# A change to a kernel

A Trainium2 kernel in Tile for eight cores. Each change is traced through the code before it is run; then its result is given, and at the end why.

## The inputs

From the reference program:

~~~python
D_MODEL = 1024
BATCH = 1
SEQ = 2048
DEPTH = 1
CTX_LEN = 256
GRID_W = 64
HG_HEADS = 8
HG_HEAD_DIM = 128
HG_WIDTH = HG_HEADS * HG_HEAD_DIM
CONV_GROUPS = 8
CONV_WIDTH = 1024
CONV_K = 3
MIX_WIDTH = HG_WIDTH + CONV_WIDTH
HG_COLS = 5 * HG_WIDTH
CONV_COLS = 4 * CONV_WIDTH
IN_COLS = HG_COLS + CONV_COLS
CHUNK = 64
EPS = 1e-6
kernel_name = 'hymba_hgrn2_shortconv_prefix_dit'
_drawn_inputs = setup_float32
def setup_float32(seed: int = 0) -> dict:
    key = jax.random.key(0)
    ks = jax.random.split(key, 13)
    f32 = jnp.float32
    x = jax.random.normal(ks[0], (BATCH, SEQ, D_MODEL), f32)
    c = jax.random.normal(ks[1], (BATCH, D_MODEL), f32)
    ctx = jax.random.normal(ks[2], (BATCH, CTX_LEN, D_MODEL), f32)
    c_ctx = jax.random.normal(ks[3], (D_MODEL,), f32)
    norm_w = 1.0 + 0.02 * jax.random.normal(ks[4], (DEPTH, D_MODEL), f32)
    w_ada = 0.5 * D_MODEL ** -0.5 * jax.random.normal(ks[5], (DEPTH, D_MODEL, 3 * D_MODEL), f32)
    b_ada = 0.02 * jax.random.normal(ks[6], (DEPTH, 3 * D_MODEL), f32)
    w_in = D_MODEL ** -0.5 * jax.random.normal(ks[7], (DEPTH, D_MODEL, IN_COLS), f32)
    hg_lb_logits = 0.1 * jax.random.normal(ks[8], (2, DEPTH + 1, HG_WIDTH), f32)
    hg_onorm_w = 1.0 + 0.02 * jax.random.normal(ks[9], (DEPTH, HG_HEAD_DIM), f32)
    conv_w = CONV_K ** -0.5 * jax.random.normal(ks[10], (DEPTH, CONV_K, CONV_WIDTH), f32)
    w_out = MIX_WIDTH ** -0.5 * jax.random.normal(ks[11], (DEPTH, MIX_WIDTH, D_MODEL), f32)
    final_norm_w = 1.0 + 0.02 * jax.random.normal(ks[12], (D_MODEL,), f32)
    return {'x': x, 'c': c, 'ctx': ctx, 'c_ctx': c_ctx, 'norm_w': norm_w, 'w_ada': w_ada,
            'b_ada': b_ada, 'w_in': w_in, 'hg_lb_logits': hg_lb_logits, 'hg_onorm_w': hg_onorm_w,
            'conv_w': conv_w, 'w_out': w_out, 'final_norm_w': final_norm_w}
def setup_float32(seed=0):
    import zlib
    import numpy as np
    out = dict(_drawn_inputs(seed))
    spreads = {}
    factors = {'ctx': 64.0,
     'c_ctx': 64.0,
     'norm_w': 6.53,
     'b_ada': 2.905,
     'hg_lb_logits': 33.684,
     'hg_onorm_w': 64.0,
     'final_norm_w': 8.357}
    for name, (base, spread) in spreads.items():
        noise = np.random.default_rng([zlib.crc32(name.encode()), seed]).standard_normal(out[name].shape)
        drawn = base * np.exp(spread * noise) if base else spread * noise
        out[name] = __import__('jax').numpy.asarray(drawn.astype(out[name].dtype))
    for name, factor in factors.items():
        out[name] = (out[name] * factor).astype(out[name].dtype)
    return out
def setup_inputs():
    return {k: jnp.asarray(v).astype(jnp.bfloat16) for k, v in setup_float32(0).items()}
~~~

## The kernel

This version passes the check below.

~~~python
from concourse import mybir
import concourse.bass as bass
from concourse.masks import make_identity
from concourse.libnrt import (
    PhysicalAddress,
    get_dma_mask_from_physical,
    logical_to_physical_core_id,
)
BF = mybir.dt.bfloat16
F32 = mybir.dt.float32
I32 = mybir.dt.int32
U16 = mybir.dt.uint16
A = mybir.AluOpType
AF = mybir.ActivationFunctionType
EPS = 1e-6
MESH = ("core_a", "core_b", "hbm")
GROUPS = [list(range(8))]
def input_shard_spec():
    return {
        "w_ada": (None, None, MESH),
        "b_ada": (None, MESH),
        "hg_lb_logits": (None, None, MESH),
        "conv_w": (None, None, MESH),
    }
def kernel(tc, ins, outs):
    nc = tc.nc
    out = outs[0]
    V, G, S, PE, SY = nc.vector, nc.gpsimd, nc.scalar, nc.tensor, nc.sync
    pid = SY.partition_id()
    with (
        tc.sbuf_pool(name="cst", bufs=1) as cst,
        tc.sbuf_pool(name="wk", bufs=1) as wk,
        tc.psum_pool(name="psum", bufs=2) as pp,
    ):
        def bank(tag, name, dt=F32, n=512):
            return pp.tile([128, n], dt, name=name, tag=tag)
        S.preload_act_table_set("silu_and_others")
        crow = cst.tile([16, 128], BF, name="crow")
        brow = cst.tile([11, 128], BF, name="brow")
        rows = cst.tile([8, 128], BF, name="rows")
        xo = [cst.tile([128, 1024], BF, name=f"xo{h}", tag=f"xo{h}") for h in range(2)]
        xc = cst.tile([32, 1024], BF, name="xc", tag="xc")
        def load_x(h):
            for gg in range(2):
                SY.dma_start(out=xo[h][64 * gg:64 * gg + 64, :],
                             in_=ins["x"][0, bass.ds(pid * 64 + 512 * (2 * h + gg), 64), :])
        wada = cst.tile([128, 8, 384], BF, name="wada", tag="ycv0")
        wav = ins["w_ada"][0].rearrange("(k p) c -> p k c", p=128)
        S.dma_start(out=wada[:, 0:4], in_=wav[:, 0:4])
        load_x(0)
        SY.dma_start(out=wada[:, 4:8], in_=wav[:, 4:8])
        load_x(1)
        G.dma_start(out=crow[0:8, :], in_=ins["c"][0].rearrange("(k p) -> k p", p=128))
        G.dma_start(out=crow[8:16, :], in_=ins["c_ctx"][:].rearrange("(k p) -> k p", p=128))
        G.dma_start(out=brow[3:11, :], in_=ins["norm_w"][0].rearrange("(k p) -> k p", p=128))
        G.dma_start(out=brow[0:3, :], in_=ins["b_ada"][0].rearrange("(k p) -> k p", p=128))
        W = [cst.tile([128, 8, 128], BF, name=f"W{j}", tag=f"W{j}") for j in range(9)]
        wv = ins["w_in"][0].rearrange("(k p) (j c) -> p j k c", p=128, j=9)
        wo = [None] + [cst.tile([128, 4, 1024], BF, name=f"wo{q_}") for q_ in range(1, 4)]
        wos = cst.tile([128, 4, 4, 128], BF, name="wos", tag="ycv0")
        woc = ins["w_out"][0].rearrange("(q k p) c -> p q k c", p=128, k=4)
        def load_w(j, after=None, k0=0):
            if after is not None:
                V.tensor_copy(out=W[j][0:1, k0, 0:1], in_=after)
            return SY.dma_start(out=W[j][:, k0:], in_=wv[:, j, k0:, bass.ds(pid * 128, 128)])
        load_w(2)
        load_w(3)
        SY.dma_start(out=rows[0:4, :], in_=ins["hg_lb_logits"][:, :, :].rearrange("a b p -> (a b) p"))
        SY.dma_start(out=rows[4:7, :], in_=ins["conv_w"][0])
        SY.dma_start(out=rows[7:8, :], in_=ins["hg_onorm_w"][:, :])
        ident = cst.tile([128, 128], BF, name="ident")
        make_identity(nc, ident[:])
        ones = cst.tile([128, 128], BF, name="ones")
        V.memset(ones[:], 1.0)
        mhalf = cst.tile([128, 4], F32, name="mhalf")
        V.memset(mhalf[:], -0.5)
        eps1 = cst.tile([128, 1], F32, name="eps1")
        V.memset(eps1[:], EPS)
        ip = cst.tile([128, 32], I32, name="ip")
        it = cst.tile([128, 32], I32, name="it")
        G.iota(ip[:], pattern=[[0, 32]], base=0, channel_multiplier=1)
        G.iota(it[:], pattern=[[1, 32]], base=0, channel_multiplier=0)
        startup = tc.manual_schedule(engines={mybir.EngineType.PE, mybir.EngineType.Activation,
                                              mybir.EngineType.DVE, mybir.EngineType.Pool})
        startup.__enter__()
        warm = bank("lv", "warm")
        def keep_warm(n, rhs):
            for _ in range(n):
                PE.matmul(warm[:, 0:rhs.shape[-1]], lhsT=ones[:], rhs=rhs, start=True, stop=True)
        ssq = cst.tile([128, 3, 2], F32, name="ssq")
        rr = cst.tile([128, 3], F32, name="rr")
        junk = cst.tile([128, 1024], BF, name="junk", tag="X0")
        hs = [cst.tile([128, 8, 2, 64], BF, name=f"hs{h}", tag=f"hs{h}") for h in range(2)] + [cst.tile([128, 8, 32], BF, name="hs2")]
        hT = [cst.tile([128, 8, 512 if g < 4 else 256], BF, name=f"hT{g}", tag=f"hT{g}") for g in range(5)]
        ada = cst.tile([128, 8, 6], F32, name="ada")
        cols = cst.tile([128, 43], F32, name="cols")
        ada1 = cst.tile([128, 3, 2], F32, name="ada1")
        sc = cst.tile([128, 2, 8], BF, name="sc")
        xs = xo + [xc]
        def sumsq(h):
            n, x = (128, xo[h]) if h < 2 else (32, xc)
            w = 512 if h == 0 else 1024
            S.activation(out=junk[0:n, 0:w], in_=x[:, 0:w], func=AF.Square, scale=1.0 / 32, accum_out=ssq[0:n, h, 0:1])
            if h:
                return
            V.scalar_tensor_tensor(out=junk[0:n, 512:1024], in0=x[:, 512:1024], scalar=1.0 / 1024, in1=x[:, 512:1024],
                                   op0=A.mult, op1=A.mult, accum_out=ssq[0:n, h, 1:2])
        def rsq(h):
            n = 128 if h < 2 else 32
            sl = slice(h, h + 1)
            G.tensor_scalar(out=rr[0:n, sl], in0=ssq[0:n, h, 0:1], scalar1=ssq[0:n, h, 1:2] if h == 0 else 0.0,
                            scalar2=EPS, op0=A.add, op1=A.add)
            G.tensor_tensor(out=rr[0:n, sl], in0=rr[0:n, sl], in1=mhalf[0:n, 0:1], op=A.pow)
        def spread(h):
            n = 128 if h < 2 else 32
            dg = dgs[h] = wk.tile([128, 128], BF, name="dg", tag="dg", bufs=2)
            V.tensor_scalar(out=dg[0:n, 0:n], in0=ident[0:n, 0:n], scalar1=rr[0:n, h:h + 1], scalar2=None, op0=A.mult)
        dgs = {}
        def normalise(h):
            n = 128 if h < 2 else 32
            dg = dgs[h]
            for b in range(2):
                pt = bank("pj" if h == 0 else "cj" if h == 1 else "tp", f"pt{h}b{b}")
                for k in range(4):
                    PE.matmul(pt[:, k * n:(k + 1) * n], lhsT=xs[h][:, (4 * b + k) * 128:(4 * b + k + 1) * 128],
                              rhs=dg[0:n, 0:n], start=True, stop=True)
                o = hs[h][:, 4 * b:4 * b + 4]
                if h < 2:
                    o = o.rearrange("p k g t -> p (k g t)")
                else:
                    o = o.rearrange("p k t -> p (k t)")
                if b == 0 and h != 1:
                    V.tensor_copy(out=o, in_=pt[:, 0:4 * n])
                else:
                    S.activation(out=o, in_=pt[:, 0:4 * n], func=AF.Copy)
        def share(g):
            src = hs[g // 2][:, :, g % 2, :] if g < 4 else hs[2][:]
            if g < 2:
                return [cc.remote_dma_broadcast_einops(hT[g][:, 4 * i:4 * i + 4], src[:, 4 * i:4 * i + 4],
                                                       remote_sem=cc.sems[(g, 9 + g)[i]], repeat="R p k t -> S p k (R t)")
                        for i in range(2)]
            return cc.remote_dma_broadcast_einops(hT[g][:], src, remote_sem=cc.sems[g], repeat="R p k t -> S p k (R t)")
        def arrive(g, inc):
            if g < 2:
                for i in range(2):
                    cc.wait_inc(cc.sems[(g, 9 + g)[i]], inc[i], acquire=[hT[g][:, 4 * i:4 * i + 4]])
            else:
                cc.wait_inc(cc.sems[g], inc, acquire=[hT[g][:]])
        def modulate(g):
            v = 0 if g < 4 else 1
            for k in range(8):
                x = hT[g][:, k]
                if g == 0 and k > 6:
                    S.activation(out=x, in_=x, func=AF.Identity, scale=gs[:, v, k:k + 1], bias=sh[:, v, k:k + 1])
                else:
                    (G if g == 4 else V).tensor_scalar(out=x, in0=x, scalar1=gs[:, v, k:k + 1], scalar2=sh[:, v, k:k + 1],
                                    op0=A.mult, op1=A.add)
        acc = tc.collective(replica_groups=GROUPS, shared_outs=[ada[:]] + [t[:] for t in hT + wo[1:]], sems=11)
        cc = acc.__enter__()
        pc0 = bank("tp", "pc0", BF, 1024)
        PE.transpose(pc0[:, 0:16], crow[:, :], ident[0:16, 0:16])
        sumsq(0)
        S.activation(out=sc[:].rearrange("p a k -> p (a k)"), in_=pc0[:, 0:16], func=AF.Silu)
        rsq(0)
        pada = bank("tp", "pada")
        for b in range(3):
            for k in range(8):
                PE.matmul(pada[:, 2 * b:2 * b + 2], lhsT=wada[:, k, b * 128:(b + 1) * 128],
                          rhs=sc[:, :, k], start=(k == 0), stop=(k == 7))
        pcb = bank("lv", "pcb", BF, 1024)
        PE.transpose(pcb[:, 0:11], brow[:, :], ident[0:11, 0:11])
        spread(0)
        V.tensor_copy(out=cols[:, 32:43], in_=pcb[:, 0:11])
        V.tensor_tensor(out=ada1[:], in0=pada[:, 0:6].rearrange("p (b v) -> p b v", b=3),
                        in1=cols[:, 32:35].unsqueeze(2).broadcast_to([128, 3, 2]), op=A.add)
        inc = cc.remote_dma_broadcast_einops(
            ada[:], ada1[:].rearrange("p b v -> p (b v)"), remote_sem=cc.sems[5], repeat="R p f -> S p R f")
        sumsq(1)
        rsq(1)
        normalise(0)
        i0 = share(0)
        V.tensor_copy(out=xc[0:1, 0:1], in_=hs[0][0:1, 7, 0, 0:1])
        SY.dma_start(out=xc[:], in_=ins["ctx"][0, bass.ds(pid * 32, 32), :])
        spread(1)
        normalise(1)
        cc.wait_inc(cc.sems[5], inc, acquire=[ada[:]])
        adav = ada[:].rearrange("p r (b v) -> p v (r b)", v=2)
        gs = cst.tile([128, 2, 8], F32, name="gs")
        sh = cst.tile([128, 2, 8], F32, name="sh")
        for v in range(2):
            V.scalar_tensor_tensor(out=gs[:, v, :], in0=adav[:, v, 8:16], scalar=1.0,
                                   in1=cols[:, 35:43], op0=A.add, op1=A.mult)
            V.tensor_copy(out=sh[:, v, :], in_=adav[:, v, 0:8])
        keep_warm(2, xo[0][:, 0:512])
        i1, i2 = share(1), share(2)
        arrive(0, i0)
        modulate(0)
        load_w(0, hs[1][0:1, 7, 0, 0:1])
        pcol = bank("lv", "pcol", BF, 1024)
        PE.transpose(pcol[:, 0:8], rows[:, :], ident[0:8, 0:8])
        V.tensor_copy(out=cols[:, 24:32], in_=pcol[:, 0:8])
        fa = cst.tile([128, 2], F32, name="fa")
        fb = cst.tile([128, 2], F32, name="fb")
        dl = cst.tile([128, 2], F32, name="dl")
        lg = cols[:, 24:28].rearrange("p (a b) -> p a b", b=2)
        V.tensor_tensor(out=dl[:], in0=lg[:, :, 0], in1=lg[:, :, 1], op=A.subtract)
        S.activation(out=dl[:], in_=dl[:], func=AF.Tanh, scale=0.5)
        V.tensor_scalar(out=fb[:], in0=dl[:], scalar1=-0.25, scalar2=0.25, op0=A.mult, op1=A.add)
        V.tensor_scalar(out=fa[:], in0=dl[:], scalar1=0.25, scalar2=0.75, op0=A.mult, op1=A.add)
        i3 = share(3)
        load_w(1, hT[0][0:1, 0, 0:1])
        arrive(1, i1)
        modulate(1)
        V.tensor_scalar(out=ip[:], in0=ip[:], scalar1=31, scalar2=None, op0=A.bitwise_and)
        V.tensor_tensor(out=ip[:], in0=ip[:], in1=it[:], op=A.bitwise_xor)
        masks = cst.tile([128, 5, 32], U16, name="masks")
        for l in range(5):
            V.tensor_scalar(out=masks[:, l, :], in0=ip[:], scalar1=float(1 << l), scalar2=None, op0=A.is_ge)
        startup.__exit__(None, None, None)
        for j in (4, 7, 5, 8, 6):
            wl = load_w(j, hT[1][0:1, 0, 0:1])
        V.tensor_copy(out=wos[0:1, 0, 0, 0:1], in_=hT[1][0:1, 0, 0:1])
        for q_ in range(4):
            SY.dma_start(out=wos[:, q_], in_=woc[:, q_, :, bass.ds(pid * 128, 128)])
        fnw = {n: cst.tile([128, 1024 // n], BF, name=f"fnw{n}") for n in (2, 4)}
        with tc.issue_after(wl.ins):
            for n in (2, 4):
                for c in range(n):
                    SY.dma_start(out=fnw[n][128 // n * c:128 // n * (c + 1), :],
                                 in_=ins["final_norm_w"][1024 // n * c:1024 // n * (c + 1)].unsqueeze(0).broadcast_to([128 // n, 1024 // n]))
        gcol = cst.tile([128, 1], F32, name="gcol")
        res = {}
        xr1 = cst.tile([128, 1024], BF, name="xr1", tag="xo1")
        xr = [xr1[:, 0:512], xr1[:, 512:1024], cst.tile([128, 512], BF, name="xr2", tag="hs0")]
        with tc.issue_after(wl.ins):
            for i, p in enumerate(((2, None), (3, None), (0, 0), (0, 1))):
                nt = 2 if p[1] is None else 4
                m, w = 128 // nt, 1024 // nt
                res[p] = xr[i][:, 0:w] if i < 2 else xr[2][:, 256 * (i - 2):256 * (i - 1)]
                for c in range(nt):
                    SY.dma_start(out=res[p][m * c:m * c + m, :],
                                 in_=ins["x"][0, bass.ds(pid * 64 + 512 * p[0] + m * (p[1] or 0), m), w * c:w * c + w])
        SY.dma_start(out=gcol[:], in_=ada[:].rearrange("p r f -> p (r f)")[:, bass.ds(pid * 2 + 32, 1)])
        NCH = (8, 8, 2)
        th, T, T16, K, Q, q, VT = [], [], [], [], [], [], []
        KA = cst.tile([128, 2, 2, 128, 8], BF, name="KA", tag="KA")
        QA = cst.tile([128, 2, 2, 128, 8], BF, name="QA", tag="QA")
        for h in range(3):
            n = NCH[h]
            T.append([cst.tile([128, 2, 128 >> l, n], F32, name=f"T{h}{l}", tag=f"T{n}_{l}", bufs=2 if l == 7 else 1) for l in range(8)])
            th.append([T[h][0][:, d] for d in range(2)])
            T16.append([cst.tile([128, 2, 128 >> l, n], BF, name=f"Tb{h}{l}", tag=f"Tb{n}_{l}") for l in range(7)])
            K.append(KA[:, h] if h < 2 else cst.tile([128, 2, 128, n], BF, name="K2"))
            VT.append(cst.tile([128, n, 128], BF, name=f"VT{h}"))
            if h < 2:
                Q.append(QA[:, h])
                q.append(cst.tile([128, 128, n], BF, name=f"q{h}", tag="q", bufs=2))
        def place(g):
            return (g // 2, 4 * (g % 2), 4) if g < 4 else (2, 0, 2)
        pend, ready, turn = [], [], [0]
        def block(name, steps, evac):
            turn[0] ^= 1
            tag = ("pj", "cj")[turn[0]]
            while sum(t == tag for t, _, _ in pend) > 1:
                flush(1)
            ps = bank(tag, name)
            for u in steps(ps):
                u()
                yield
            pend.append((tag, name, lambda: evac(ps)))
        def flush(n=None):
            for _ in range(len(pend) if n is None else n):
                _, name, ev = pend.pop(0)
                ev()
                ready.append(name)
        def cols_of(j, g):
            n = 512 if g < 4 else 256
            def steps(ps):
                return [lambda k=k: PE.matmul(ps[:, 0:n], lhsT=W[j][:, k, :], rhs=hT[g][:, k, :],
                                              start=(k == 0), stop=(k == 7)) for k in range(8)]
            return steps
        def zblock(g, d):
            h, c0, n = place(g)
            def evac(ps):
                f = th[h][d][:, :, c0:c0 + n]
                S.activation(out=f.rearrange("p t c -> p c t"),
                             in_=ps[:, 0:128 * n].rearrange("p (c t) -> p c t", t=128), func=AF.Tanh, scale=0.5)
                S.activation(out=f, in_=f, func=AF.Identity, scale=fb[:, d:d + 1], bias=fa[:, d:d + 1])
            return block(f"z{g}{d}", cols_of(2 + d, g), evac)
        def qblock(g):
            h, c0, n = place(g)
            def evac(ps):
                S.activation(out=q[h][:, :, c0:c0 + n].rearrange("p t c -> p c t"),
                             in_=ps[:].rearrange("p (c t) -> p c t", t=128), func=AF.Copy)
            return block(f"q{g}", cols_of(0, g), evac)
        def vblock(g):
            h, c0, n = place(g)
            def steps(ps):
                def unit(i, k0):
                    for k in range(k0, k0 + 4):
                        PE.matmul(ps[:, i * 128:(i + 1) * 128], lhsT=hT[g][:, k, 128 * i:128 * i + 128],
                                  rhs=W[1][:, k, :], start=(k == 0), stop=(k == 7))
                return [lambda i=i, k0=k0: unit(i, k0) for i in range(n) for k0 in (0, 4)]
            def evac(ps):
                S.activation(out=VT[h][:, c0:c0 + n, :].rearrange("p c v -> p (c v)"), in_=ps[:, 0:128 * n], func=AF.Copy)
            return block(f"v{g}", steps, evac)
        def kprep(h):
            for d in range(2):
                V.tensor_scalar(out=K[h][:, d], in0=th[h][d], scalar1=-1.0, scalar2=1.0, op0=A.mult, op1=A.add)
        def tree(h, eng=None):
            for l in range(7):
                src = T[h][l][:].rearrange("p d (b e) c -> p (d b) e c", e=2)
                G.tensor_tensor(out=T[h][l + 1][:].rearrange("p d b c -> p (d b) c"),
                                in0=src[:, :, 0, :], in1=src[:, :, 1, :], op=A.mult)
                if eng is not None and l < 6:
                    eng.tensor_copy(out=T16[h][l + 1][:], in_=T[h][l + 1][:])
        def cast(h, l):
            if l > 6:
                return
            S.activation(out=T16[h][l][:], in_=T[h][l][:], func=AF.Copy)
        def scale_blocks(h, l, arr, d, e):
            n, c = NCH[h], 1 << l
            x = arr[:, :, :, :].rearrange("p m (b e i) c -> p m b e i c", e=2, i=c)
            t = T16[h][l][:].rearrange("p d (b e) c -> p d b e c", e=2)
            dT, dA = d
            nb = 64 >> l
            a = x[:, dA, :, e]
            return V.tensor_tensor(out=a, in0=a,
                            in1=t[:, dT, :, 1 - e, :].unsqueeze(2).broadcast_to([128, nb, c, n]), op=A.mult)
        def update_k(h, l):
            scale_blocks(h, l, K[h], (0, 0), 0)
            scale_blocks(h, l, K[h], (1, 1), 1)
        def update_q(h, l):
            scale_blocks(h, l, Q[h], (0, 1), 1)
            scale_blocks(h, l, Q[h], (1, 0), 0)
        def interleaved(arr, l, j, ch):
            c = 1 << l
            full = arr[:]
            pstride = full.ap[0][0]
            off = full.offset + (32 * j) * 8 + ch
            return bass.AP(full.tensor, off, [[pstride, 128], [2 * c * 8, 16 // c], [128 * 8 + c * 8, 2], [8, c]])
        def merged(arr, l):
            c = 1 << l
            full = arr[:]
            x = cst.tile([128, 8, 128], BF, name="X", tag=f"X{l % 2}")
            S.activation(
                out=x[:].rearrange("p c (b e i) -> p c b e i", e=2, i=c), func=AF.Copy,
                in_=bass.AP(full.tensor, full.offset,
                            [[full.ap[0][0], 128], [1, 8], [2 * c * 8, 64 // c], [128 * 8 + c * 8, 2], [8, c]]))
            return x
        At = []
        def intra(h, nfs):
            At.append(cst.tile([128, 8, 128], BF, name=f"At{h}"))
            at = At[h]
            D = wk.tile([128, 8, 32], BF, name="D", tag="D", bufs=2)
            kd = cst.tile([128, 8, 128], BF, name="kd", tag="xc")
            V.tensor_tensor(out=kd[:].rearrange("p c t -> p t c"), in0=K[h][:, 0], in1=K[h][:, 1], op=A.add)
            flush()
            fill(8 if h else 2)
            ps = bank("lv", f"lvd{h}")
            for ch in range(8):
                for j in range(4):
                    b = slice(32 * j, 32 * j + 32)
                    PE.matmul(ps[b, 32 * ch:32 * ch + 32], lhsT=kd[:, ch, b], rhs=q[h][:, b, ch],
                              start=True, stop=True, tile_position=(0, 32 * j))
            x = merged(K[h], 0)
            if h == 0:
                cast(h, 1)
            S.activation(out=D[:].rearrange("p c t -> p (c t)"), in_=ps[:, 0:256], func=AF.Copy)
            V.tensor_tensor(out=Q[h][:, 1], in0=q[h][:], in1=T16[h][0][:, 0], op=A.mult)
            V.tensor_tensor(out=Q[h][:, 0], in0=q[h][:], in1=T16[h][0][:, 1], op=A.mult)
            for l in range(5):
                nf = nfs[l]
                update_k(h, l)
                flush()
                if h == 0:
                    cast(h, l + 2)
                xn = merged(K[h], l + 1)
                fill(nf)
                ps = bank("lv", f"lv{l}h{h}")
                for ch in range(8):
                    for j in range(4):
                        PE.matmul(ps[32 * j:32 * j + 32, 32 * ch:32 * ch + 32], lhsT=x[:, ch, 32 * j:32 * j + 32],
                                  rhs=interleaved(Q[h], l, j, ch), start=True, stop=True, tile_position=(0, 32 * j))
                V.copy_predicated(out=D[:], mask=masks[:, l, :].unsqueeze(1).broadcast_to([128, 8, 32]),
                                  data=ps[:, 0:256].rearrange("p (c t) -> p c t", t=32))
                update_q(h, l)
                x = xn
                yield l
            for j in range(4):
                b = slice(32 * j, 32 * j + 32)
                V.tensor_copy(out=at[b, :, b], in_=D[b, :, :])
            flush()
            fill(nfs[5])
            ps = bank("lv", f"lv5h{h}")
            for ch in range(8):
                for j in range(4):
                    b = slice(32 * j, 32 * j + 32)
                    o = slice(32 * (j ^ 1), 32 * (j ^ 1) + 32)
                    PE.matmul(ps[b, 32 * ch:32 * ch + 32], lhsT=x[:, ch, b], rhs=Q[h][:, (j & 1) ^ 1, o, ch],
                              start=True, stop=True, tile_position=(0, 32 * j))
            for j in range(4):
                b = slice(32 * j, 32 * j + 32)
                o = slice(32 * (j ^ 1), 32 * (j ^ 1) + 32)
                S.activation(out=at[b, :, o], in_=ps[b, 0:256].rearrange("p (c t) -> p c t", t=32), func=AF.Copy)
            update_k(h, 5)
            x = merged(K[h], 6)
            update_q(h, 5)
            yield 5
            flush()
            fill(nfs[6])
            ps = bank("lv", f"lv6h{h}")
            for ch in range(8):
                for j in range(4):
                    b = slice(32 * j, 32 * j + 32)
                    e = j // 2
                    o = slice(64 * (1 - e), 64 * (1 - e) + 64)
                    PE.matmul(ps[b, 64 * ch:64 * ch + 64], lhsT=x[:, ch, b], rhs=Q[h][:, 1 - e, o, ch],
                              start=True, stop=True, tile_position=(0, 32 * j))
            for e in range(2):
                b = slice(64 * e, 64 * e + 64)
                o = slice(64 * (1 - e), 64 * (1 - e) + 64)
                S.activation(out=at[b, :, o], in_=ps[b, :].rearrange("p (c t) -> p c t", t=64), func=AF.Copy)
            update_k(h, 6)
            update_q(h, 6)
            yield 6
        KT = [cst.tile([128, 2, n, 128], BF, name=f"KT{h}", tag=f"KT{n}", bufs=1 if n == 2 else 2) for h, n in enumerate(NCH)]
        def ktrans(h):
            n = NCH[h]
            for d in range(2):
                ps = bank("tp", f"kt{h}{d}", BF, 1024)
                for ch in range(n):
                    PE.transpose(ps[:, ch * 128:(ch + 1) * 128], K[h][:, d, :, ch], ident[:])
                o = KT[h][:, d].rearrange("p c k -> p (c k)")
                if d == 0:
                    S.activation(out=o, in_=ps[:, 0:128 * n], func=AF.Copy)
                else:
                    V.tensor_copy(out=o, in_=ps[:, 0:128 * n])
        St = [[cst.tile([128, 8, 128], BF, name=f"St{d}{h}") for h in range(2)] for d in range(2)]
        sctx = cst.tile([128, 2, 128], BF, name="sctx")
        def state(d, c):
            return St[d][c // 8][:, c % 8, :]
        h_done = [False]
        def ubank(d, chunks):
            ps = bank(("tp", "lv" if h_done[0] else "tp")[d], f"u{d}c{chunks[0]}")
            for i, c in enumerate(chunks):
                if c == (15, 0)[d]:
                    continue
                h, ch = (2, c - 16) if c >= 16 else (c // 8, c % 8)
                PE.matmul(ps[:, 128 * i:128 * i + 128], lhsT=KT[h][:, d, ch, :], rhs=VT[h][:, ch, :], start=True, stop=True)
            return ps
        def decay(d, c):
            h, ch = (2, c - 16) if c >= 16 else (c // 8, c % 8)
            return T[h][7][:, d, 0, ch:ch + 1]
        def ctx_states():
            for d in range(2):
                order = ((16, 17), (17, 16))[d]
                ps = ubank(d, order)
                V.tensor_copy(out=sctx[:, d, :], in_=ps[:, 0:128])
                V.scalar_tensor_tensor(out=state(d, 0 if d == 0 else 15), in0=sctx[:, d, :], scalar=decay(d, order[1]),
                                       in1=ps[:, 128:256], op0=A.mult, op1=A.add)
        def chain(plan):
            banks = [ubank(d, ch) for d, ch in plan]
            for i in range(4):
                for (d, ch), ps in zip(plan, banks):
                    c = ch[i]
                    nx = c + 1 if d == 0 else c - 1
                    if 0 <= nx <= 15:
                        V.scalar_tensor_tensor(out=state(d, nx), in0=state(d, c), scalar=decay(d, c),
                                               in1=ps[:, 128 * i:128 * i + 128], op0=A.mult, op1=A.add)
        yhg = [cst.tile([128, 8, 64], BF, name=f"yhg{g}") for g in range(4)]
        ycv = [cst.tile([128, 8, 64], BF, name=f"ycv{g}", tag="ycv0" if g == 2 else f"ycv{g}") for g in range(4)]
        sg = [cst.tile([128, 512], BF, name=f"sg{g}", tag=f"sg{g}") for g in range(4)]
        def slot(y, g):
            return y[g][:]
        def byrank(a):
            return a.rearrange("p (r i) -> p r i", i=64)
        pos, rs = {}, {}
        rb = [wk.tile([128, 2, 4], BF, name=f"rb{h}") for h in range(2)]
        def outputs(g):
            h, c0 = g // 2, 4 * (g % 2)
            po = pos[g] = bank("lv", f"po{g}")
            for i in range(4):
                ch, c = c0 + i, 4 * g + i
                o = po[:, i * 128:(i + 1) * 128]
                PE.matmul(o, lhsT=VT[h][:, ch, :], rhs=At[h][:, ch, :], start=True, stop=False)
                PE.matmul(o, lhsT=state(0, c), rhs=Q[h][:, 1, :, ch], start=False, stop=False)
                PE.matmul(o, lhsT=state(1, c), rhs=Q[h][:, 0, :, ch], start=False, stop=True)
            sq = wk.tile([128, 512], BF, name="sq", tag="sq", bufs=2)
            S.activation(out=sq[:], in_=po[:], func=AF.Square)
            yield
            p2 = bank("tp", f"pss{g}")
            for i in range(4):
                PE.matmul(p2[:, i:i + 1], lhsT=sq[:, 128 * i:128 * i + 128], rhs=ones[:, 0:1], start=True, stop=True)
            r4 = wk.tile([128, 4], F32, name="r4", tag="r4", bufs=2)
            V.tensor_scalar(out=r4[:], in0=p2[:, 0:4], scalar1=1.0 / 128, scalar2=EPS, op0=A.mult, op1=A.add)
            G.tensor_tensor(out=rb[h][:, g % 2], in0=r4[:], in1=mhalf[:], op=A.pow)
            yield
        def spread_norms(h):
            dr = tc.dram_tile([128, 8], BF, name=f"dr{h}")
            rs[h] = wk.tile([128, 128, 2, 4], BF, name="rs", tag="rs", bufs=1)
            SY.dma_start(out=dr[:, :], in_=rb[h][:].rearrange("p g i -> p (g i)"))
            SY.dma_start(out=rs[h][:].rearrange("p t g i -> p (t g i)"),
                         in_=dr[:, :].flatten().unsqueeze(0).broadcast_to([128, 1024]))
        def normed(g):
            y1 = wk.tile([128, 512], BF, name="y1", tag="y1", bufs=1)
            V.scalar_tensor_tensor(out=y1[:].rearrange("p (i t) -> p i t", i=4), in0=pos[g][:].rearrange("p (i t) -> p i t", i=4),
                                   scalar=cols[:, 31:32], in1=rs[g // 2][:, :, g % 2, :].rearrange("p t i -> p i t"),
                                   op0=A.mult, op1=A.mult)
            V.tensor_tensor(out=slot(yhg, g), in0=byrank(y1[:]), in1=byrank(sg[g][:]), op=A.mult)
            send(0, g)
        up = [cst.tile([128, 8, 66], BF, name=f"up{i}") for i in range(2)]
        for u in up:
            V.memset(u[:, :, 0:1], 0.0)
            V.memset(u[:, :, 65:66], 0.0)
        def conv(g):
            cg = wk.tile([128, 512], BF, name="cg", tag="cg", bufs=2)
            sl = wk.tile([128, 512], BF, name="sl", tag="sl", bufs=2)
            u = up[g % 2]
            a = [wk.tile([128, 8, 64], BF, name=f"cva{t}", tag=f"cva{t}", bufs=1) for t in range(3)]
            def e_cg(ps):
                S.activation(out=cg[:], in_=ps[:], func=AF.Copy)
            def e_h(ps):
                V.tensor_tensor(out=u[:, :, 1:65], in0=ps[:].rearrange("p (r w) -> p r w", w=64),
                                in1=cg[:].rearrange("p (r w) -> p r w", w=64), op=A.mult)
                for t in range(2):
                    S.activation(out=a[t][:], in_=u[:, :, t:t + 64], func=AF.Copy, scale=cols[:, 28 + t:29 + t])
                V.tensor_scalar(out=a[2][:], in0=u[:, :, 2:66], scalar1=cols[:, 30:31], scalar2=None, op0=A.mult)
            def e_gate(ps):
                S.activation(out=sl[:], in_=ps[:], func=AF.Silu)
                V.tensor_tensor(out=a[0][:], in0=a[0][:], in1=a[1][:], op=A.add)
                V.tensor_tensor(out=a[0][:], in0=a[0][:], in1=a[2][:], op=A.add)
            def e_bg(ps):
                bv = wk.tile([128, 512], BF, name="bv", tag="bv", bufs=2)
                V.tensor_tensor(out=bv[:], in0=ps[:], in1=a[0][:].rearrange("p r w -> p (r w)"), op=A.mult)
                V.tensor_tensor(out=slot(ycv, g), in0=byrank(bv[:]), in1=byrank(sl[:]), op=A.mult)
                if g < 2 and not opened:
                    held.append(g)
                else:
                    send(1, g)
            for j, ev in ((7, e_cg), (5, e_h), (8, e_gate), (6, e_bg)):
                yield from block(f"c{j}g{g}", cols_of(j, g), ev)
        def gate(g):
            def evac(ps):
                S.activation(out=sg[g][:], in_=ps[:], func=AF.Silu)
            return block(f"g{g}", cols_of(4, g), evac)
        yart = [[cst.tile([128, 2, 8, 64], BF, name=f"yar{b}{h}", tag=f"W{2 * b + h}") for h in range(2)] for b in range(2)]
        yar = [[yart[b][g // 2][:, g % 2] for g in range(4)] for b in range(2)]
        incs = {}
        opened, held = [], []
        def link(b, g):
            if b == 1 and g < 2:
                return fcc, fcc.sems[4 + g]
            return ycc, ycc.sems[4 * b + g]
        def send(b, g):
            c, sem = link(b, g)
            incs[b, g] = c.remote_dma_broadcast_einops(yar[b][g][:], (yhg, ycv)[b][g][:], remote_sem=sem,
                                                       rearrange="R p S f -> S p R f")
        def recv(b, g):
            c, sem = link(b, g)
            c.wait_inc(sem, incs[b, g], acquire=[yar[b][g][:]])
        order = tc.manual_schedule(engines={mybir.EngineType.PE, mybir.EngineType.Activation,
                                            mybir.EngineType.Pool, mybir.EngineType.DVE})
        order.__enter__()
        def work():
            first = [zblock(0, 0), zblock(0, 1)]
            for _ in range(2):
                for it in first:
                    for _ in range(4):
                        next(it)
                        yield
            for it in first:
                for _ in it:
                    yield
            for g, d in ((1, 0), (1, 1), (2, 0), (2, 1)):
                yield from zblock(g, d)
            for g in (0, 1):
                yield from qblock(g)
            for g, d in ((3, 0), (3, 1)):
                yield from zblock(g, d)
            for g in (2, 3):
                yield from qblock(g)
            for d in range(2):
                yield from zblock(4, d)
            for g in (0, 1, 4, 2, 3):
                yield from vblock(g)
            for g in (2, 3, 0, 1):
                yield from gate(g)
            for g in (2, 3, 0, 1):
                yield from conv(g)
        stream = work()
        def fill(n):
            return [next(stream, "end") for _ in range(n)][-1] != "end"
        def until(name):
            while name not in ready:
                if not any(nm == name for _, nm, _ in pend):
                    next(stream, None)
                else:
                    flush()
        pcs, s2s, sent, rooted = {}, {}, [], []
        def tiles(p):
            return 2 if p[1] is None else 4
        def opart(p, b):
            g, sub = p
            nt = tiles(p)
            m, w = 128 // nt, 1024 // nt
            lo = 0 if sub is None else 32 * sub
            h, gg = g // 2, g % 2
            first = p not in pcs
            if first:
                pcs[p] = bank(("cj", "pj")[gg] if h else "lv", f"pc{g}{sub}")
            def mm(lhsT, rhs, start, stop):
                for c in range(nt):
                    PE.matmul(pcs[p][m * c:m * c + m, 0:w], lhsT=lhsT, rhs=rhs(slice(w * c, w * c + w)),
                              start=start, stop=stop, tile_position=(0, m * c))
            direct = p in res
            if first and not direct:
                mm(ident[:, 64 * gg + lo:64 * gg + lo + m], lambda cs: xo[h][:, cs], True, False)
                yield
            for r in range(8):
                mm(yar[b][g][:, r, lo:lo + m], lambda cs: wo[2 * b + r // 4][:, r % 4, cs], first and direct and r == 0, r == 7 and not first)
                yield
        def square(p):
            w = 1024 // tiles(p)
            s2 = s2s[p] = wk.tile([128, 2], F32, name="s2", tag="s2", bufs=2)
            if p in res:
                y = cst.tile([128, 512], F32, name="y", tag=("hs1", "W4")[len(sent) % 2])
                V.tensor_tensor(out=y[:, 0:w], in0=pcs[p][:, 0:w], in1=res[p], op=A.add)
                pcs[p] = y
            S.activation(out=junk2[:, 0:w], in_=pcs[p][:, 0:w], func=AF.Square, accum_out=s2[:, 0:1])
            if p == (1, 1):
                yw = s2s[p, "w"] = cst.tile([128, 256], BF, name="yw", tag="hs1")
                V.tensor_tensor(out=yw[:, 0:w], in0=pcs[p][:, 0:w], in1=fnw[tiles(p)][:], op=A.mult)
        def final(p):
            return fin[p[0]][:] if p[1] is None else fin[p[0]][:, p[1]]
        def stats(p):
            w, s2 = 1024 // tiles(p), s2s[p]
            if p[0] == 1:
                pq = bank("tp", f"pq{p[0]}{p[1]}")[:, 0:1]
                PE.matmul(pq, lhsT=fold[tiles(p)], rhs=s2[:, 0:1], start=True, stop=True)
            else:
                pq = s2[:, 0:1]
                t = cst.tile([128, 2], F32, name="s4", tag="T8_2")
                for k, m in enumerate((64, 32)[:tiles(p) // 2]):
                    for b in range(0, 128, m):
                        V.tensor_copy(out=t[b:b + m, k:k + 1], in_=s2[b ^ m:(b ^ m) + m, 0:1])
                    V.tensor_tensor(out=pq, in0=pq, in1=t[:, k:k + 1], op=A.add)
            if rooted:
                S.activation(out=s2[:, 1:2], in_=pq, func=AF.Sqrt, scale=1.0 / 1024, bias=eps1[:])
                V.reciprocal(out=s2[:, 1:2], in_=s2[:, 1:2])
            else:
                V.tensor_scalar(out=s2[:, 1:2], in0=pq, scalar1=1.0 / 1024, scalar2=EPS, op0=A.mult, op1=A.add)
                G.tensor_tensor(out=s2[:, 1:2], in0=s2[:, 1:2], in1=mhalf[:, 0:1], op=A.pow)
        def scale(p):
            w, s2 = 1024 // tiles(p), s2s[p]
            if (p, "w") in s2s:
                V.tensor_scalar(out=final(p)[:, 0, :], in0=s2s[p, "w"][:, 0:w], scalar1=s2[:, 1:2], scalar2=None, op0=A.mult)
                return
            V.scalar_tensor_tensor(out=final(p)[:, 0, :], in0=pcs[p][:, 0:w], scalar=s2[:, 1:2], in1=fnw[tiles(p)][:],
                                   op0=A.mult, op1=A.mult)
        def finish(p):
            stats(p)
            scale(p)
        def collect(p):
            g, sub = p
            nt = tiles(p)
            m = 128 // nt
            ra = fcc.sems[(2, 3, 0, 1)[g] if not sub else 6 + g]
            rb_ = fcc.sems[8] if p == (1, 1) else fcc.sems[9] if p == (3, None) else ra
            for arm in tc.SwitchCoreId([mybir.EngineType.Pool], n=128):
                r = arm.logical % 8
                base = arm.logical - r
                t = logical_to_physical_core_id(base)
                pa = PhysicalAddress.from_phys(t)
                mask = get_dma_mask_from_physical(int(arm) % 128, t)
                if r:
                    fcc.remote_dma(final(p)[:, r, :], final(p)[:, 0, :], remote_sem=ra if r < 4 else rb_, pid=pa.pnc, routing_id=pa.rid,
                                   dma_engine_mask=mask)
                else:
                    adds = [bin(get_dma_mask_from_physical(logical_to_physical_core_id(base + s), t)).count("1")
                            for s in range(1, 8)]
                    if p == (3, None):
                        fcc.wait_inc(ra, sum(adds[:3]), acquire=[final(p)[:, 0:4, :]])
                        fcc.wait_inc(rb_, sum(adds[3:]), acquire=[final(p)[:, 4:8, :]])
                    elif p != (1, 1):
                        fcc.wait_inc(ra, sum(adds), acquire=[final(p)])
                    else:
                        fcc.wait_inc(ra, sum(adds[:3]), acquire=[final(p)[:, 0:4, :]])
                        store(G, p, 2, near)
                        store(G, p, 3, near)
                        fcc.wait_inc(rb_, sum(adds[3:]), acquire=[final(p)[:, 4:8, :]])
                        store(G, p, 3, far)
            sent.append(p)
        near, far, whole = slice(0, 4), slice(4, 8), slice(0, 8)
        def store(eng, p, c, rs_):
            nt, w = tiles(p), 1024 // tiles(p)
            o = out[0, 512 * p[0]:512 * p[0] + 512, w * c:w * c + w].rearrange("(r s i) j -> s i r j", s=nt // 2, r=8)[p[1] or 0]
            eng.dma_start(out=o[:, rs_, :], in_=final(p)[128 // nt * c:128 // nt * (c + 1), rs_, :])
        def drive(it, n=None):
            k = 0
            while (n is None or k < n) and next(it, "end") != "end":
                k += 1
        until("z10")
        sumsq(2)
        rsq(2)
        arrive(2, i2)
        modulate(2)
        until("z11")
        cast(0, 0)
        kprep(0)
        tree(0)
        spread(2)
        arrive(3, i3)
        modulate(3)
        until("q0")
        normalise(2)
        i4 = share(4)
        arrive(4, i4)
        modulate(4)
        until("q1")
        started = False
        for l in intra(0, (6, 8, 8, 8, 10, 10, 12)):
            if not started and l >= 4 and "z31" in ready:
                started = True
                kprep(1)
                G.tensor_copy(out=T16[1][0][:], in_=T[1][0][:])
                tree(1, G)
        until("q3")
        assert started
        wo[0] = cst.tile([128, 4, 1024], BF, name="wo0", tag="T8_0")
        dgf = wk.tile([128, 128], BF, name="dgf")
        gbc = cst.tile([128, 128], BF, name="gbc")
        for l in intra(1, (8,) * 7):
            if l == 0:
                until("z41")
                kprep(2)
                cast(2, 0)
                tree(2, G)
                ktrans(0)
            if l == 1:
                V.tensor_scalar(out=dgf[:], in0=ident[:], scalar1=gcol[:, 0:1], scalar2=None, op0=A.mult)
                for k in range(2):
                    update_k(2, k)
            if l == 2:
                pg = bank("tp", "pg")
                PE.matmul(pg[:, 0:128], lhsT=ones[:], rhs=dgf[:], start=True, stop=True)
                S.activation(out=gbc[:], in_=pg[:, 0:128], func=AF.Copy)
                for k in range(2, 5):
                    update_k(2, k)
            if l == 3:
                for k in range(5, 7):
                    update_k(2, k)
                V.tensor_tensor(out=wos[:].rearrange("p q k c -> p (q k) c"), in0=wos[:].rearrange("p q k c -> p (q k) c"),
                                in1=gbc[:].unsqueeze(1).broadcast_to([128, 16, 128]), op=A.mult)
                iw = [cc.remote_dma_broadcast_einops(wo[q_][:], wos[:, q_], remote_sem=cc.sems[5 + q_],
                                                     repeat="R p k c -> S p k (R c)") for q_ in (1, 2, 3)]
                for q_ in (1, 2, 3):
                    cc.wait_inc(cc.sems[5 + q_], iw[q_ - 1], acquire=[wo[q_][:]])
            if l == 4:
                ktrans(2)
                until("v3")
            if l == 5:
                ctx_states()
            if l == 6:
                chain([(0, (0, 1, 2, 3))])
        flush()
        fill(9)
        flush()
        acc.__exit__(None, None, None)
        ybl = tc.collective(replica_groups=GROUPS, shared_outs=[yart[0][0][:], yart[0][1][:], yart[1][1][:], wo[0][:]], sems=9)
        ycc = ybl.__enter__()
        iw0 = ycc.remote_dma_broadcast_einops(wo[0][:], wos[:, 0], remote_sem=ycc.sems[8], repeat="R p k c -> S p k (R c)")
        ktrans(1)
        fill(8)
        flush()
        chain([(0, (4, 5, 6, 7))])
        fill(4)
        h_done[0] = True
        chain([(1, (15, 14, 13, 12)), (0, (8, 9, 10, 11))])
        flush()
        fill(6)
        chain([(1, (11, 10, 9, 8)), (0, (12, 13, 14, 15))])
        flush()
        fill(6)
        fill(4)
        h_done[0] = False
        def rest():
            for c in ((7, 6, 5, 4), (3, 2, 1, 0)):
                chain([(1, c)])
                yield
        def run(gens, nf):
            gens = list(gens)
            while gens:
                for it in list(gens):
                    if next(it, "end") == "end":
                        gens.remove(it)
                        continue
                    flush()
                    fill(nf)
        until("g1")
        run([outputs(2), outputs(3), rest()], 4)
        spread_norms(1)
        fill(22)
        flush()
        normed(2)
        flush()
        fill(2)
        normed(3)
        run([outputs(0), outputs(1)], 3)
        spread_norms(0)
        ycc.wait_inc(ycc.sems[8], iw0, acquire=[wo[0][:]])
        foldt = cst.tile([128, 2, 128], F32, name="fold", tag="X0")
        fold = {2: foldt[:, 0], 4: foldt[:, 1]}
        junk2 = cst.tile([128, 512], BF, name="junk2", tag="X1")
        for c in range(2):
            V.tensor_copy(out=fold[2][:, 64 * c:64 * c + 64], in_=ident[:, 0:64])
            V.tensor_tensor(out=fold[2][:, 64 * c:64 * c + 64], in0=fold[2][:, 64 * c:64 * c + 64], in1=ident[:, 64:128], op=A.add)
        for c in range(4):
            V.tensor_tensor(out=fold[4][:, 32 * c:32 * c + 32], in0=fold[2][:, 0:32], in1=fold[2][:, 32:64], op=A.add)
        until("c6g3")
        fill(11)
        flush()
        assert "c8g1" in ready
        S.preload_act_table_set("sqrt_and_others")
        rooted.append(1)
        for b in (0, 1):
            recv(b, 2)
            drive(opart((2, None), b))
        normed(0)
        normed(1)
        square((2, None))
        flush()
        recv(0, 3)
        recv(1, 3)
        drive(opart((3, None), 0))
        it = opart((3, None), 1)
        drive(it, 2)
        stats((2, None))
        for b, g in ((0, 0), (0, 1)):
            recv(b, g)
        ybl.__exit__(None, None, None)
        fin = [cst.tile([128, 2, 8, 256] if g < 2 else [128, 8, 512], BF, name=f"fin{g}", tag=("KA", "QA", "hT2", "hT3")[g])
               for g in range(4)]
        with tc.collective(replica_groups=GROUPS, shared_outs=[yart[1][0][:]] + [t[:] for t in fin], sems=10) as fcc:
            opened.append(1)
            for g in held:
                send(1, g)
            scale((2, None))
            collect((2, None))
            drive(it)
            square((3, None))
            stats((3, None))
            until("c6g1")
            scale((3, None))
            collect((3, None))
            recv(1, 0)
            def piece(p, last=None, b0=1, n=6):
                for b in (0, 1):
                    it = opart(p, b)
                    if last is not None and b == b0:
                        drive(it, n)
                        finish(last)
                        collect(last)
                    drive(it)
                square(p)
            piece((0, 0))
            piece((0, 1), (0, 0))
            recv(1, 1)
            piece((1, 0))
            finish((0, 1))
            collect((0, 1))
            piece((1, 1), (1, 0), 0, 8)
            finish((1, 1))
            collect((1, 1))
            with tc.If(pid == 0):
                for p in sent:
                    todo = [(c, whole) for c in range(tiles(p))]
                    if p == (3, None):
                        todo = [(0, near), (1, near), (0, far), (1, far)]
                    if p == (1, 1):
                        todo = [(0, near), (1, whole), (0, far), (2, far)]
                    for c, rs_ in todo:
                        store(SY, p, c, rs_)
        order.__exit__(None, None, None)
~~~

## The check

Each version is built for the chip and then run in the instruction-level simulator with its race detector on. The run must end, and the outputs must be finite and agree with the reference within bounds. A version can fail by a data race, a semaphore race, a deadlock, NaN or inf, wrong values, a read of memory that it has not written, or a refusal by the build. The simulator fills memory that was never written with NaN and refuses most reads of bytes that still belong to an earlier tile. Tile gives a tile its slot at its first write; tiles of one tag take their slots in the order in which the code first writes them, while other ready work may be reordered; a deadlock over slots is found when the kernel is built.

## Change 1, to the kernel above

~~~diff
--- before.py
+++ after.py
@@ -597,7 +597,7 @@
                     next(stream, None)
                 else:
                     flush()
-        pcs, s2s, sent, rooted = {}, {}, [], []
+        pcs, s2s, sent = {}, {}, []
         def tiles(p):
             return 2 if p[1] is None else 4
         def opart(p, b):
@@ -624,7 +624,7 @@
             w = 1024 // tiles(p)
             s2 = s2s[p] = wk.tile([128, 2], F32, name="s2", tag="s2", bufs=2)
             if p in res:
-                y = cst.tile([128, 512], F32, name="y", tag=("hs1", "W4")[len(sent) % 2])
+                y = cst.tile([128, 512], F32, name="y", tag=("hs1", "W4")[p in ((3, None), (0, 1))])
                 V.tensor_tensor(out=y[:, 0:w], in0=pcs[p][:, 0:w], in1=res[p], op=A.add)
                 pcs[p] = y
             S.activation(out=junk2[:, 0:w], in_=pcs[p][:, 0:w], func=AF.Square, accum_out=s2[:, 0:1])
@@ -635,7 +635,7 @@
             return fin[p[0]][:] if p[1] is None else fin[p[0]][:, p[1]]
         def stats(p):
             w, s2 = 1024 // tiles(p), s2s[p]
-            if p[0] == 1:
+            if p == (1, 1):
                 pq = bank("tp", f"pq{p[0]}{p[1]}")[:, 0:1]
                 PE.matmul(pq, lhsT=fold[tiles(p)], rhs=s2[:, 0:1], start=True, stop=True)
             else:
@@ -645,22 +645,15 @@
                     for b in range(0, 128, m):
                         V.tensor_copy(out=t[b:b + m, k:k + 1], in_=s2[b ^ m:(b ^ m) + m, 0:1])
                     V.tensor_tensor(out=pq, in0=pq, in1=t[:, k:k + 1], op=A.add)
-            if rooted:
-                S.activation(out=s2[:, 1:2], in_=pq, func=AF.Sqrt, scale=1.0 / 1024, bias=eps1[:])
-                V.reciprocal(out=s2[:, 1:2], in_=s2[:, 1:2])
-            else:
-                V.tensor_scalar(out=s2[:, 1:2], in0=pq, scalar1=1.0 / 1024, scalar2=EPS, op0=A.mult, op1=A.add)
-                G.tensor_tensor(out=s2[:, 1:2], in0=s2[:, 1:2], in1=mhalf[:, 0:1], op=A.pow)
+            S.activation(out=s2[:, 1:2], in_=pq, func=AF.Sqrt, scale=1.0 / 1024, bias=eps1[:])
         def scale(p):
             w, s2 = 1024 // tiles(p), s2s[p]
+            V.reciprocal(out=s2[:, 1:2], in_=s2[:, 1:2])
             if (p, "w") in s2s:
                 V.tensor_scalar(out=final(p)[:, 0, :], in0=s2s[p, "w"][:, 0:w], scalar1=s2[:, 1:2], scalar2=None, op0=A.mult)
                 return
             V.scalar_tensor_tensor(out=final(p)[:, 0, :], in0=pcs[p][:, 0:w], scalar=s2[:, 1:2], in1=fnw[tiles(p)][:],
                                    op0=A.mult, op1=A.mult)
-        def finish(p):
-            stats(p)
-            scale(p)
         def collect(p):
             g, sub = p
             nt = tiles(p)
@@ -822,7 +815,6 @@
         flush()
         assert "c8g1" in ready
         S.preload_act_table_set("sqrt_and_others")
-        rooted.append(1)
         for b in (0, 1):
             recv(b, 2)
             drive(opart((2, None), b))
@@ -854,24 +846,32 @@
             scale((3, None))
             collect((3, None))
             recv(1, 0)
-            def piece(p, last=None, b0=1, n=6):
+            def both(p, n=None, then=None):
                 for b in (0, 1):
                     it = opart(p, b)
-                    if last is not None and b == b0:
-                        drive(it, n)
-                        finish(last)
-                        collect(last)
+                    if then is not None and b == n // 16:
+                        drive(it, n % 16)
+                        then()
                     drive(it)
-                square(p)
-            piece((0, 0))
-            piece((0, 1), (0, 0))
+            def leave(p):
+                scale(p)
+                collect(p)
+            both((0, 0))
+            square((0, 0))
+            both((0, 1), 22, lambda: stats((0, 0)))
+            square((0, 1))
+            leave((0, 0))
             recv(1, 1)
-            piece((1, 0))
-            finish((0, 1))
-            collect((0, 1))
-            piece((1, 1), (1, 0), 0, 8)
-            finish((1, 1))
-            collect((1, 1))
+            both((1, 0))
+            stats((0, 1))
+            leave((0, 1))
+            square((1, 0))
+            stats((1, 0))
+            leave((1, 0))
+            both((1, 1))
+            square((1, 1))
+            stats((1, 1))
+            leave((1, 1))
             with tc.If(pid == 0):
                 for p in sent:
                     todo = [(c, whole) for c in range(tiles(p))]
~~~

### Trace

1. The diff in order.
- `rooted` leaves the tuple.
- In `square`, the tag of `y` is chosen by `p in ((3, None), (0, 1))` instead of `len(sent) % 2` (tags hs1, W4).
- In `stats`, the PE fold is kept only for (1,1). (1,0) takes the DVE fold through `s4` (tag T8_2), so one `pq` bank of tag tp goes.
- The non-rooted branch goes and Sqrt is unconditional. The reciprocal on `s2[:, 1:2]` moves into `scale`. `finish` goes.
- `rooted.append(1)` goes.
- `piece` becomes `both` and `leave`, with a new order of `square`, `stats`, `scale` and `collect` over (0,0), (0,1), (1,0), (1,1).

2. Names. `rooted` was read only in `stats` and appended once after the sqrt preload; all three places go. `finish` was called only in `piece` and the tail, both replaced. `both` with default arguments tests `then is not None and b == n // 16`; with `then` None the left side stops the evaluation, so `None // 16` is never formed. The lambda takes no arguments and `then()` passes none. Closed.

3. Does any `stats` call change arithmetic through the removed branch? The first call is `stats((2, None))`, which stood after `rooted.append(1)`. Every call therefore already took the Sqrt path with `bias=eps1[:]`. The same path runs now, with the same sqrt set preloaded.

4. Is the reciprocal applied exactly once per piece, after the Sqrt? Pairs in code order:
- `stats((2, None))`, then `scale((2, None))` inside `fcc`.
- `stats((3, None))`, then its `scale` after `until("c6g1")`.
- `stats((0, 0))` in the lambda, then `leave((0, 0))`.
- `stats((0, 1))`, `leave((0, 1))`; then (1,0) and (1,1) likewise.

Each `scale` runs once. ACT writes `s2[:,1:2]`, DVE inverts it in place, and DVE reads it as a scalar. All are tracked tile accesses, so the ACT to DVE edge and the DVE read after write get waits. In the (1,1) case the reciprocal precedes the early `return`, so the `yw` path is covered.

5. Does the `y` tag move?
- Old values: (2,None) with `sent` empty gives hs1; (3,None) with one sent gives W4; (0,0) with two gives hs1; (0,1) with three gives W4, since (0,0) was collected inside its second half.
- New values: the test is False, True, False, True, giving hs1, W4, hs1, W4.

With the old formula and the new order (0,1) would have seen two sent and taken hs1; the explicit test avoids that. The slot is 2048 B for `hs1` (8·2·64·2) and `y` needs 512·4 = 2048 B.

6. Can the hs1 or W4 slots deadlock? The hs1 sequence is hs1, y(2), y(0,0), yw(1,1).
- y(2) is last read by `scale((2, None))`, before `square((0, 0))`.
- y(0,0) is now read later, by `leave((0, 0))` after `square((0, 1))`. The next hs1 writer is `square((1, 1))`, further down. `square((0, 1))` writes W4 and does not need hs1.
- W4: y(3) is last read by `scale((3, None))`, before `square((0, 1))`.

No writer waits on a reader behind it in its own queue.

7. `s2`, tag s2, two slots, six tiles in order (2), (3), (0,0), (0,1), (1,0), (1,1).
- (0,0) needs the slot of (2): its `scale` is earlier.
- (0,1) needs the slot of (3): its `scale` is earlier. At this point (0,0) and (0,1) are both live, filling two slots.
- (1,0) needs the slot of (0,0): `leave((0, 0))` precedes `square((1, 0))`.
- (1,1) needs the slot of (0,1): `leave((0, 1))` precedes it.

Two suffice at each step.

8. Is (1,0) correct through the DVE fold? `tiles` is 4, so both shifts run.
- k=0, m=64: t[0:64,0] from s2[64:128], t[64:128,0] from s2[0:64], then added in place.
- k=1, m=32: b=0,32,64,96 reads from 32,0,96,64, then added.

Each partition i ends with the sum over the four partitions equal to i mod 32, which is what `fold[4]` yields by summing identity blocks. Both columns of `t` are written before being read. The T8_2 slot passes from s4 of (0,1) to s4 of (1,0) after DVE's earlier adds. The adds have both inputs and the output on all 128 partitions from 0, so no pair of SBUF inputs starts in different quadrants. The Sqrt reads SBUF instead of PSUM, legal for ScalarE.

9. PSUM banks, tag lv, two slots: po0, po1, (0,0), (0,1), (1,0), (1,1).
- `square` of (0,0) copies its bank into y and rebinds `pcs`, so the bank frees there. (1,0) takes it after `square((0, 0))`.
- (1,1) takes the bank of (0,1), read only in `square((0, 1))`.
- The bank of (1,0) lives until `scale((1, 0))`, with no third claimant.

Tag tp loses one tile, and `pq` of (1,1) follows older finished ones.

10. Does the callback split a matmul group wrongly? For (0,1) `direct` is true, so each half yields 8 times. n=22 gives b=1 and 6 steps, then `stats((0, 0))`, which issues only DVE and ACT work, then `drive(it)` for the last 2. The group's start at b=0, r=0 and stop at b=1, r=7 are untouched. (1,0) and (1,1) each do 9 then 8 steps with `ident` first, unbroken.

11. Semaphores and Pool order. `collect` runs for (2), (3), (0,0), (0,1), (1,0), (1,1), as before, so `sent`, the chosen sems and the `tc.If` stores are unchanged. `recv(1, 1)` still stands after the collect of (0,0) and before (1,0). Could core 0 block others by waiting on Pool? Its `held` sends for g 0 and 1 are issued at the start of `fcc`, before any collect, so the others' pieces do not need anything behind the wait. `scale` writes its final region before its own `collect`.

12. Can DVE and ACT cross under the manual order? `square((0, 1))` precedes `scale((0, 0))` on DVE; the former needs PE's finished bank, and PE needs nothing from (0,0)'s tail. `stats((0, 0))` sits in code before the last PE steps, and no PE step reads its result. All edges point backward in code order, so no cycle forms.

13. Weighing: no fault stands. The riskiest access is y(0,0) in hs1 held across `square((0, 1))`; the line `tag=("hs1", "W4")[p in ((3, None), (0, 1))]` keeps the second piece off it, and the two s2 slots just suffice. The forecast is a pass.

Verdict before the run: it passes the check (chance of passing: 94 in 100).

### Result

The version passed the check.

## Why change 1 passed

A near version deadlocked:

~~~text
concourse.bass_interp.DeadlockException: Deadlock detected!
Tile y_2543 (needed by I-2544, InstTensorTensor from kernel.py::628) is waiting for a slot of tag 'hs1' of pool 'cst' (bufs=1); all of that tag's slots are held by y_2464.
If the tiles on a line above must be live at the same time, raise bufs= for their tag or give some of them another tag.
Core 0, ins I-2545, InstActivation from kernel.py::630 deadlocked waiting for instruction I-2544, InstTensorTensor from kernel.py::628 to complete in instruction I-2545
Core 0, ins I-2546, InstReciprocal from kernel.py::651 deadlocked waiting for instruction I-2544, InstTensorTensor from kernel.py::628 to start in instruction I-2546
[cut]
~~~

From that version to this one:

~~~diff
--- before.py
+++ after.py
@@ -625,5 +625,5 @@
             s2 = s2s[p] = wk.tile([128, 2], F32, name="s2", tag="s2", bufs=2)
             if p in res:
-                y = cst.tile([128, 512], F32, name="y", tag=("hs1", "W4")[len(sent) % 2])
+                y = cst.tile([128, 512], F32, name="y", tag=("hs1", "W4")[p in ((3, None), (0, 1))])
                 V.tensor_tensor(out=y[:, 0:w], in0=pcs[p][:, 0:w], in1=res[p], op=A.add)
                 pcs[p] = y
@@ -636,5 +636,5 @@
         def stats(p):
             w, s2 = 1024 // tiles(p), s2s[p]
-            if p[0] == 1:
+            if p == (1, 1):
                 pq = bank("tp", f"pq{p[0]}{p[1]}")[:, 0:1]
                 PE.matmul(pq, lhsT=fold[tiles(p)], rhs=s2[:, 0:1], start=True, stop=True)
@@ -867,5 +867,7 @@
             leave((0, 1))
             square((1, 0))
-            both((1, 1), 8, lambda: (stats((1, 0)), leave((1, 0))))
+            stats((1, 0))
+            leave((1, 0))
+            both((1, 1))
             square((1, 1))
             stats((1, 1))
~~~

The easiest break was the slot of `y` in tag hs1. The new order runs `square((0, 1))` before `leave((0, 0))`, so the `y` of (0,0) must outlive the first write of the `y` of (0,1). The pool `cst` has `bufs=1` and tag hs1 keeps that count, so with its one slot the two need different tags in this order.

The old test `len(sent) % 2` was tied to `collect`. In the former order (0,0) had been collected, so `sent` held three entries at `square((0, 1))` and W4 was chosen. In the new order it holds two, and hs1 would be chosen again. The line `tag=("hs1", "W4")[p in ((3, None), (0, 1))]` fixes the tag by piece: hs1, W4, hs1, W4.

The near version kept the old test. Its message says `y_2543` waits for hs1, held by `y_2464`. They are the tiles of (0,1) and (0,0): the InstReciprocal follows the blocked InstTensorTensor and its InstActivation at once, and `square((0, 1))` is the only writer of a `y` that is directly followed by a `scale`. The other two hunks concern only (1,0) and (1,1), which come behind the blocked write. The InstReciprocal, that of `scale((0, 0))`, waits for the blocked InstTensorTensor to start, so the read that would free the slot stands behind the write that needs it. The message states that the tag's only slot is held. A tile's release depends on all of its accessors, so the slot comes free only after its last reader.

The other lifetimes hold too: `s2` needs two slots at most, and each `lv` bank is free before its next claimant.

On a chip. No chip run of this version is shown, and a pass in the simulator leaves that open.

The trace in hindsight. The forecast was right. Steps 5 and 6 decided it: they gave the hs1, W4, hs1, W4 sequence and step 5 named the hs1 choice that the old test would make.

Step 11 is false: "Its `held` sends for g 0 and 1 are issued at the start of `fcc`, before any collect". Counting the `fill` calls, 301 of the 308 steps of `work` are consumed after `fill(11)`, so c6g1 is unfinished. `held` contains only 0; the send of (1,1) comes at `until("c6g1")`, after `collect((2, None))`. The conclusion stands, since a `wait_inc` as used here holds no engine and that send still precedes the later collects.

The pass settles the doubts on `s2`, the DVE fold of (1,0) and the split of (0,1) for the simulator.

To carry over. When calls are reordered, recompute every tag chosen from a running count such as `len(sent)`, and check that no two tiles live together land on one single-slot tag.
